# A change to a kernel

A Trainium2 kernel in raw Bass. Each change is traced through the code before it is run; then its result is given, and at the end why.

## The inputs

From the reference program:

~~~python
D_MODEL = 1024
BATCH = 1
SEQ = 512
DEPTH = 1
DEC_BATCH = 8
DEC_SEQ = 16
PAST_LEN = 512
CHUNK = 64
Q_BLOCK = 128
MIX_WIDTH = D_MODEL
SB_HEADS = 8
SB_HEAD_DIM = MIX_WIDTH // 2 // SB_HEADS
SB_WIDTH = SB_HEADS * SB_HEAD_DIM
MLA_HEADS = 8
MLA_NOPE_DIM = 64
MLA_ROPE_DIM = 32
MLA_V_DIM = (MIX_WIDTH - SB_WIDTH) // MLA_HEADS
MLA_WIDTH = MLA_HEADS * MLA_V_DIM
MLA_Q_RANK = 384
MLA_KV_RANK = 256
MLA_QK_DIM = MLA_NOPE_DIM + MLA_ROPE_DIM
MLA_SCALE = MLA_QK_DIM ** -0.5
ROPE_BASE = 10000.0
IN_SPLITS = (SB_WIDTH, 2 * SB_WIDTH, 3 * SB_WIDTH,
             3 * SB_WIDTH + MLA_Q_RANK, 3 * SB_WIDTH + MLA_Q_RANK + MLA_KV_RANK)
IN_WIDTH = 3 * SB_WIDTH + MLA_Q_RANK + MLA_KV_RANK + MLA_ROPE_DIM
PEER_HEADS = 8
PEER_N_KEYS = 128
PEER_N_EXPERTS = PEER_N_KEYS * PEER_N_KEYS
PEER_KEY_DIM = 256
PEER_HALF = PEER_KEY_DIM // 2
PEER_TOPK = 16
PEER_TOKEN_BLOCK = 256
ADA_SCALE = 0.5
NORM_EPS = 1e-6
kernel_name = 'sb_mla_peer_streaming_encoder_step'
def setup_inputs(seed: int = 0) -> dict:
    key = jax.random.key(seed)
    ks = iter(jax.random.split(key, 40))
    f32 = jnp.float32
    def nrm(shape, scale):
        return jax.random.normal(next(ks), shape, f32) * scale
    def gain(shape):
        return 1.0 + 0.02 * jax.random.normal(next(ks), shape, f32)
    L, D = DEPTH, D_MODEL
    return {
        'x_prompt': nrm((BATCH, SEQ, D), 1.0),
        'x_sample': nrm((DEC_BATCH, DEC_SEQ, D), 1.0),
        'c_prompt': nrm((BATCH, D), 1.0),
        'c_sample': nrm((DEC_BATCH, D), 1.0),
        'cache_sb_k': nrm((L, DEC_BATCH, PAST_LEN, SB_HEADS, SB_HEAD_DIM), 1.0),
        'cache_sb_v': nrm((L, DEC_BATCH, PAST_LEN, SB_HEADS, SB_HEAD_DIM), 1.0),
        'cache_mla_ckv': nrm((L, DEC_BATCH, PAST_LEN, MLA_KV_RANK), 1.0),
        'cache_mla_krope': nrm((L, DEC_BATCH, PAST_LEN, MLA_ROPE_DIM), 1.0),
        'w_ada': nrm((L, D, 6 * D), ADA_SCALE * D ** -0.5),
        'b_ada': nrm((L, 6 * D), 0.01),
        'g_mix_pre': gain((L, D)),
        'g_mix_post': gain((L, D)),
        'g_ffn_pre': gain((L, D)),
        'g_ffn_post': gain((L, D)),
        'w_in': nrm((L, D, IN_WIDTH), D ** -0.5),
        'g_q_lat': gain((L, MLA_Q_RANK)),
        'g_kv_lat': gain((L, MLA_KV_RANK)),
        'w_uq': nrm((L, MLA_Q_RANK, MLA_HEADS * MLA_QK_DIM), MLA_Q_RANK ** -0.5),
        'w_uk': nrm((L, MLA_KV_RANK, MLA_HEADS, MLA_NOPE_DIM), MLA_KV_RANK ** -0.5),
        'w_uv': nrm((L, MLA_KV_RANK, MLA_HEADS, MLA_V_DIM), MLA_KV_RANK ** -0.5),
        'g_sb_out': gain((L, SB_WIDTH)),
        'g_mla_out': gain((L, MLA_WIDTH)),
        'w_out': nrm((L, MIX_WIDTH, D), MIX_WIDTH ** -0.5),
        'w_peer_q': nrm((L, D, PEER_HEADS * PEER_KEY_DIM), D ** -0.5),
        'sub_keys_1': nrm((L, PEER_N_KEYS, PEER_HALF), PEER_HALF ** -0.5),
        'sub_keys_2': nrm((L, PEER_N_KEYS, PEER_HALF), PEER_HALF ** -0.5),
        'u_experts': nrm((L, PEER_N_EXPERTS, D), D ** -0.5),
        'v_experts': nrm((L, PEER_N_EXPERTS, D), 1.0),
    }
def setup_inputs(seed=0):
    import zlib
    import numpy as np
    out = dict(_drawn_inputs(seed))
    spreads = {}
    factors = {'g_ffn_post': 8.0, 'g_q_lat': 2.751}
    for name, (base, spread) in spreads.items():
        noise = np.random.default_rng([zlib.crc32(name.encode()), seed]).standard_normal(out[name].shape)
        drawn = base * np.exp(spread * noise) if base else spread * noise
        out[name] = jnp.asarray(drawn.astype(out[name].dtype))
    for name, factor in factors.items():
        out[name] = (out[name] * factor).astype(out[name].dtype)
    return out
~~~

## The kernel

This version passes the check below. Parts that the changes do not touch are left out, as marked.

~~~python
import math
from contextlib import ExitStack
import numpy as np
import concourse.bass as bass
from concourse import mybir
F32 = mybir.dt.float32
U32 = mybir.dt.uint32
BF16 = mybir.dt.bfloat16
F32R = mybir.dt.float32r
ALU = mybir.AluOpType
ACT = mybir.ActivationFunctionType
AX_X = mybir.AxisListType.X
P = 128
D = 1024
KD = D // P
# ... lines 16 to 20 left out
N = SEQ + NSEQ * STEP
NT = N // P
PT = SEQ // P
HALF = N // 2
GT = 2
DT = NT - GT
DN = DT * P
CHUNK = 64
H = 8
HD = 64
# ... lines 31 to 35 left out
QK = HD + ROPE
LAT = QR + KVR + ROPE
INW = 3 * SBW + LAT
NKEYS = 128
TOPK = 16
# ... lines 41 to 49 left out
HI, LO = 0, 1
# ... lines 51 to 67 left out
def constant_table():
    t = np.zeros((P, NCONST), np.float32)
    def put(name, a):
        at, n = CCOL[name]
# ... lines 72 to 90 left out
class Step:
    def __init__(self, eng, sem, at=0):
        self.eng, self.sem, self.n = eng, sem, at
# ... lines 94 to 99 left out
def build(nc, A):
# ... lines 101 to 103 left out
    def sb(name, kb, shape, dt=F32):
        return nc.alloc_sbuf_tensor_at(name, shape, dt, offset=BASE + int(kb * KB))
    def run(phase):
        mine = {}
        def sem(name):
            if name not in mine:
                mine[name] = nc.alloc_semaphore(name)
            return mine[name]
        phase(nc, A, env | {"sem": sem, "env": env})
        nc.clear_and_free_semaphores(list(mine.values()))
        nc.all_engine_barrier()
    with ctx:
        PS = ctx.enter_context(nc.psum_tensor("PS", [P, 8, 512], F32))
# ... lines 117 to 124 left out
        stat = sb("stat", 8.65625, [P, 8, 16])
# ... lines 126 to 128 left out
        env = dict(locals())
# ... lines 130 to 133 left out
def phase_condition_and_project(nc, A, env):
    sb, sem, PS, ident = (env[k] for k in ("sb", "sem", "PS", "ident"))
    const, vecT, adaT, coef, stat, cT, x, hT = (env[k] for k in ("const", "vecT", "adaT", "coef", "stat", "cT", "x", "hT"))
# ... lines 137 to 140 left out
    win = [[sb(f"win_{'hl'[s]}{i}", 102 + 32 * i + 16 * s, [P, KD * SBW], F32R) for s in (HI, LO)] for i in range(2)]
# ... lines 142 to 149 left out
    junk = sb("junk", 203, [P, D])
# ... lines 151 to 180 left out
    with nc.Block() as block:
# ... lines 182 to 218 left out
        def _(act):
# ... lines 220 to 224 left out
            for t in range(NT):
# ... lines 226 to 228 left out
                act.activation(junk[:], x[:, t, :], ACT.Square, accum_out=stat[:, 0, t:t + 1]).then_inc(x_sq, 1)
            act.wait_ge(x_rstd, 1)
            act.activation(stat[:, 1, 0:NT], stat[:, 1, 0:NT], ACT.Sqrt).then_inc(x_sqrt, 1)
            act.wait_ge(x_rstd, 2)
            def normed(t):
                if t >= 2:
                    act.wait_ge(xT_psum, 2 * (t - 1))
                act.activation(xn[t % 2][:], x[:, t, :], ACT.Copy, scale=stat[:, 2, t:t + 1]).then_inc(xn_ready, 1)
            def upper(t):
                cols = slice(t * P, (t + 1) * P)
                act.wait_ge(hT_ready, 2 * (t + 1))
                act.activation(hin[HI][:, :, cols], hT[:, :, cols], ACT.Copy).then_inc(h_hi, 1)
            def keys(t):
# ... lines 242 to 252 left out
            def upper_columns(g, i=0):
# ... lines 254 to 258 left out
                act.activation(win[g % 2][HI][:, half(g, i)], raw[:, half(g, i)], ACT.Copy).then_inc(w_hi, 1)
# ... lines 260 to 365 left out
        def _(dve):
# ... lines 367 to 377 left out
            dve.tensor_scalar(stat[:, 1, 0:NT], stat[:, 0, 0:NT], 1.0 / D, EPS, ALU.mult, ALU.add).then_inc(x_rstd, 1)
            dve.wait_ge(x_sqrt, 1)
            dve.reciprocal(stat[:, 2, 0:NT], stat[:, 1, 0:NT]).then_inc(x_rstd, 1)
# ... lines 381 to 383 left out
            dve.tensor_tensor(adaT[:, 0:m, :], PS[:, 2, 0:m * NC_].rearrange("p (m c) -> p m c", c=NC_),
                              vecT[:, VROW["b_ada"]:VROW["b_ada"] + m].unsqueeze(2).broadcast_to((P, m, NC_)), ALU.add).then_inc(ada_ready, 1)
            dve.wait_ge(ada_ready, 1)
            dve.tensor_scalar(coef[:, 0], adaT[:, SC1:SC1 + KD, :], 1.0, None, ALU.add).then_inc(ada_ready, 1)
# ... lines 388 to 395 left out
            def lower(t):
                cols = slice(t * P, (t + 1) * P)
                dve.wait_ge(h_hi, t + 1)
                dve.tensor_tensor(hin[LO][:, :, cols], hT[:, :, cols], hin[HI][:, :, cols], ALU.subtract).then_inc(h_lo, 1)
# ... lines 400 to 426 left out
def modulate(dve, step, out, psum, scale, shift, t, b, done):
# ... lines 428 to 438 left out
    dve.tensor_tensor(dst, dst, h, ALU.add).then_inc(done, 1)
def phase_latents(nc, A, env):
    sb, sem, PS, C, ident = (env[k] for k in ("sb", "sem", "PS", "C", "ident"))
    vecT, stat, lat, junk, qT = (env[k] for k in ("vecT", "stat", "lat", "junk", "qT"))
    CQ, CK = QR // P, KVR // P
# ... lines 444 to 486 left out
    with nc.Block() as block:
# ... lines 488 to 512 left out
        def _(act):
            for t in range(NT):
                for j, (a, b) in enumerate(((nq, nkv), (nkv, nrope))):
                    if t + j:
                        act.wait_ge(l_sq, 2 * t + j)
                    act.activation(junk[:, 0:b - a], lat[:, t, a:b], ACT.Square, accum_out=stat[:, 3 + j, t:t + 1]).then_inc(l_sq, 1)
            act.wait_ge(l_var, 2)
            act.activation(stat[:, 3:5, 0:NT], stat[:, 3:5, 0:NT], ACT.Sqrt).then_inc(l_sqrt, 1)
            act.wait_ge(l_rstd, 1)
            for t in range(NT):
                act.activation(lat[:, t, nq:nkv], lat[:, t, nq:nkv], ACT.Copy, scale=stat[:, 5, t:t + 1]).then_inc(qn_ready, 1)
# ... lines 524 to 615 left out
        def _(dve):
            step = Step(dve, l_step)
            dve.wait_ge(l_sq, 2 * NT)
            dve.tensor_scalar(stat[:, 3, 0:NT], stat[:, 3, 0:NT], 1.0 / QR, EPS, ALU.mult, ALU.add).then_inc(l_var, 1)
            dve.tensor_scalar(stat[:, 4, 0:NT], stat[:, 4, 0:NT], 1.0 / KVR, EPS, ALU.mult, ALU.add).then_inc(l_var, 1)
# ... lines 621 to 629 left out
            dve.reciprocal(stat[:, 5:7, 0:NT], stat[:, 3:5, 0:NT]).then_inc(l_rstd, 1)
# ... lines 631 to 668 left out
def phase_prompt_attention(nc, A, env):
    sb, sem, PS, C, ident = (env[k] for k in ("sb", "sem", "PS", "C", "ident"))
    stat, qz, kT, vt, qmT, kmT, vm = (env[k] for k in ("stat", "qz", "kT", "vt", "qmT", "kmT", "vm"))
# ... lines 672 to 687 left out
    S = {n: sem("pa_" + n) for n in names}
    ROUNDS = [(i, hp) for i in range(PT) for hp in range(H // 2)]
    R = len(ROUNDS)
# ... lines 691 to 693 left out
    with nc.Block() as block:
# ... lines 695 to 709 left out
        def _(act):
# ... lines 711 to 720 left out
            def softmax(r):
# ... lines 722 to 725 left out
                for j in range(2):
                    act.activation(pr[:, j, 0:w], PS[:, 2 + j, 0:w], ACT.Exp, bias=peak[:, j:j + 1], scale=MLA_SCALE,
                                   accum_out=total[:, j:j + 1]).then_inc(S["p_exp"], 1)
# ... lines 729 to 809 left out
        def _(dve):
# ... lines 811 to 824 left out
            def weights(r):
# ... lines 826 to 833 left out
                dve.scalar_tensor_tensor(out=t1[:, :, 0:w], in0=PS[:, 0:2, 0:w], scalar=0.0, in1=t1[:, :, 0:w],
                                         op0=ALU.max, op1=ALU.add).then_inc(S["soft"], 1)
            weights(0)
            for r, (i, hp) in enumerate(ROUNDS):
# ... lines 838 to 842 left out
                for j in range(2):
                    rev = (lambda b: b[:, j, last::-1])
                    dve.tensor_tensor_scan(rev(t2), C["ones"][:, 0:1].broadcast_to((P, w)), rev(t1), 0.0, ALU.mult, ALU.add).then_inc(S["tail"], 1)
# ... lines 846 to 853 left out
            dve.wait_ge(S["ada_psum"], R)
            dve.tensor_tensor(adaT[:, 2 * KD:NM, :], rest.rearrange("p (m c) -> p m c", c=NC_),
                              vecT[:, 2 * KD:NM].unsqueeze(2).broadcast_to((P, NREST, NC_)), ALU.add).then_inc(S["ada_ready"], 1)
            dve.wait_ge(S["ada_ready"], 1)
            dve.tensor_scalar(coef[:, 1], adaT[:, SC2:SC2 + KD, :], 1.0, None, ALU.add).then_inc(S["coef_step"], 1)
# ... lines 859 to 862 left out
def phase_sample_attention(nc, A, env):
    sb, sem, PS, C, ident = (env[k] for k in ("sb", "sem", "PS", "C", "ident"))
    stat, qT, kT, qmT, ckvT, krT, qabsT, osT, omT = (env[k] for k in ("stat", "qT", "kT", "qmT", "ckvT", "krT", "qabsT", "osT", "omT"))
    KBLK, CQ, CK = PAST // P, SBW // P, KVR // P
# ... lines 867 to 888 left out
    S = {n: sem("sa_" + n) for n in names}
    IN = {n: [sem(f"sa_{n}{i}") for i in range(2)] for n in ("kc_in", "vc_in", "cc_in", "kr_in", "new_in")}
    turn = [S["turn0"], S["turn1"]]
    KV, OWN = CQ + CK + 1, 4
    PER = OWN + KV
# ... lines 894 to 933 left out
    with nc.Block() as block:
        @block.sync
        def _(sp):
# ... lines 937 to 951 left out
            with sp.Fori(1, NSEQ // 2) as it:
                for e in range(2):
                    sp.wait_ge(S["turned"], it * (2 * PER) + ((e - 2) * PER + KV))
# ... lines 955 to 960 left out
        def _(pool):
# ... lines 962 to 968 left out
            def body(pair, e, more, caches):
# ... lines 970 to 974 left out
                pool.tensor_tensor(t2[:, new], t2[:, new], C["new_drop"], ALU.add).then_inc(S["logit_kept"], 1)
            loop(pool, body)
        @block.scalar
        def _(act):
# ... lines 979 to 992 left out
            def softmax(b):
                act.wait_ge(S["s_bias"], b + 1)
                act.activation(pr[:], s, ACT.Exp, bias=peak, scale=MLA_SCALE, accum_out=total).then_inc(S["p_exp"], 1)
# ... lines 996 to 1021 left out
        def _(pe):
# ... lines 1023 to 1027 left out
            def cache_pieces(e, count, ns, bank_of, before):
                for n in ns:
                    bank = bank_of(n)
                    if n < CQ:
                        src, arrived, rows, width = kc[e], "kc_in", P, slice(n * P, (n + 1) * P)
                    elif n < CQ + CK:
                        src, arrived, rows, width = cc[e], "cc_in", P, slice((n - CQ) * P, (n - CQ + 1) * P)
                    else:
                        src, arrived, rows, width = kr[e], "kr_in", QK, slice(0, QK)
# ... lines 1037 to 1042 left out
            def scores(b):
# ... lines 1044 to 1055 left out
                pe.matmul(s_new, qrot[:], wide(krT[:, bass.ds(b * STEP, STEP)]), start=False, stop=True).then_inc(S["s_psum"], 1)
# ... lines 1057 to 1095 left out
            for h in range(H):
                rows = slice((h % 2) * HD, (h % 2 + 1) * HD)
# ... lines 1098 to 1102 left out
        def _(dve):
            def copy(dst, src):
                return dve.tensor_copy(dst, src)
            def queries(b):
                for j in range(2):
                    rows = slice(j * HD, (j + 1) * HD)
# ... lines 1109 to 1112 left out
                dve.tensor_copy(qabs[:].rearrange("p c (h q) -> p c h q", q=STEP), qabsT[:, :, :, bass.ds(b * STEP, STEP)]).then_inc(S["q_ready"], 1)
# ... lines 1114 to 1119 left out
            def weights(b, weights_turned):
# ... lines 1121 to 1125 left out
                dve.scalar_tensor_tensor(out=t1[:], in0=z, scalar=0.0, in1=t1[:], op0=ALU.max, op1=ALU.add).then_inc(S["soft"], 1)
# ... lines 1127 to 1133 left out
                dve.tensor_tensor_scan(t2[:, ::-1], C["ones"][:, 0:1].broadcast_to((P, KEYS)), t1[:, ::-1], 0.0, ALU.mult, ALU.add).then_inc(S["tail"], 1)
# ... lines 1135 to 1139 left out
            def body(pair, e, more, caches):
# ... lines 1141 to 1148 left out
                for j in range(2):
                    rows = slice(j * HD, (j + 1) * HD)
# ... lines 1151 to 1156 left out
def phase_merge(nc, A, env):
    sb, sem, PS, C, ident = (env[k] for k in ("sb", "sem", "PS", "C", "ident"))
    vecT, adaT, coef, stat, x, hT, osT, omT = (env[k] for k in ("vecT", "adaT", "coef", "stat", "x", "hT", "osT", "omT"))
# ... lines 1160 to 1167 left out
    junk = sq[:].rearrange("p c n -> p (c n)")[:, 0:D]
# ... lines 1169 to 1172 left out
    S = {n: sem("mg_" + n) for n in names}
    wout_in = [sem(f"mg_wout_in{k}") for k in range(2)]
    wq_in = nc.alloc_semaphore("wq_in")
# ... lines 1176 to 1179 left out
    with nc.Block() as block:
# ... lines 1181 to 1196 left out
        def _(act):
            for g, (o, _) in enumerate(groups):
                act.activation(sq[:, g * CW:(g + 1) * CW, :], o[:], ACT.Square).then_inc(S["squared"], 1)
# ... lines 1200 to 1204 left out
            act.activation(stat[:, 0, 0:2 * NT], stat[:, 0, 0:2 * NT], ACT.Sqrt).then_inc(S["g_sqrt"], 1)
            act.wait_ge(S["g_rstd"], 1)
            def attention_half(t):
                act.wait_ge(S["oa_psum"], t + 1)
                act.activation(y[:, t, :].rearrange("p (b n) -> p b n", b=2), PS[:, 0:2, :], ACT.Copy,
                               scale=stat[:, 1, 2 * t:2 * t + 1]).then_inc(S["ya_ready"], 1)
            def mean_square(src, row, t, ready, count, squared, var, sqrt):
# ... lines 1212 to 1214 left out
                act.activation(junk, src, ACT.Square, accum_out=stat[:, row, t:t + 1]).then_inc(S[squared], 1)
                act.wait_ge(S[var], t + 1)
                act.activation(stat[:, row, t:t + 1], stat[:, row, t:t + 1], ACT.Sqrt).then_inc(S[sqrt], 1)
            attention_half(0)
            for t in range(NT):
# ... lines 1220 to 1224 left out
                act.activation(xn[t % 2][:], x[:, t, :], ACT.Copy, scale=stat[:, 5, t:t + 1]).then_inc(S["xn_ready"], 1)
# ... lines 1226 to 1228 left out
        def _(pe):
# ... lines 1230 to 1238 left out
            pe.wait_ge(S["squared"], 2)
# ... lines 1240 to 1246 left out
            def project(t):
                for g, (o, _) in enumerate(groups):
# ... lines 1249 to 1253 left out
                    else:
                        pe.wait_ge(S[("ya_ready", "y_ready")[g]], t)
# ... lines 1256 to 1277 left out
        def _(dve):
# ... lines 1279 to 1286 left out
            dve.wait_ge(S["squared"], 2)
# ... lines 1288 to 1292 left out
            dve.tensor_scalar(stat[:, 0, 0:2 * NT], PS[:, 0, 0:2 * NT], 1.0 / SBW, EPS, ALU.mult, ALU.add).then_inc(S["g_var"], 1)
            dve.wait_ge(S["g_sqrt"], 1)
            dve.reciprocal(stat[:, 1, 0:2 * NT], stat[:, 0, 0:2 * NT]).then_inc(S["g_rstd"], 1)
            dve.wait_ge(S["g_rstd"], 1)
            def factor(row, t, squared, var, sqrt, done):
                dve.wait_ge(S[squared], t + 1)
                dve.tensor_scalar(stat[:, row, t:t + 1], stat[:, row, t:t + 1], 1.0 / D, EPS, ALU.mult, ALU.add).then_inc(S[var], 1)
                dve.wait_ge(S[sqrt], t + 1)
                dve.reciprocal(stat[:, row + 1, t:t + 1], stat[:, row, t:t + 1]).then_inc(S[done], 1)
# ... lines 1302 to 1305 left out
            for t in range(NT):
# ... lines 1307 to 1309 left out
                dve.scalar_tensor_tensor(out=v, in0=PS[:, 2:4, :], scalar=stat[:, 1, 2 * t + 1:2 * t + 2], in1=v,
                                         op0=ALU.mult, op1=ALU.add).then_inc(S["y_ready"], 1)
# ... lines 1312 to 1318 left out
                dve.tensor_tensor(x[:, t, :], x[:, t, :], y[:, t, :], ALU.add).then_inc(S["x1_ready"], 1)
# ... lines 1320 to 1323 left out
def phase_keys(nc, A, env):
    sb, sem, PS, C, ident = (env[k] for k in ("sb", "sem", "PS", "C", "ident"))
# ... lines 1326 to 1329 left out
    SHORT = TOPK // 2
# ... lines 1331 to 1343 left out
    eidx = sb("eidx", 14.5, [P, GT, H * TOPK], U32)
    egate = sb("egate", 15.5, [P, GT, H * TOPK])
    htok = sb("htok", 122, [P, GT, D])
# ... lines 1347 to 1352 left out
    S = {n: sem("pk_" + n) for n in names}
    sk_in = sem("pk_sk_in")
    with nc.Block() as block:
# ... lines 1356 to 1360 left out
        def _(act):
# ... lines 1362 to 1379 left out
            for n in range(2 * GT):
                t, b = divmod(n, 2)
                act.wait_ge(S["h_psum"], n + 1)
                act.activation(htok[:, t, b * 512:(b + 1) * 512], PS[:, b, :], ACT.Copy).then_inc(S["h_turned"], 1)
# ... lines 1384 to 1390 left out
        def _(pe):
# ... lines 1392 to 1428 left out
            pe.wait_ge(S["gates"], 1)
            for t in range(DT):
                if t >= 2:
                    pe.wait_ge(S[f"sel_ready{t % 2}"], t // 2)
                for i in range(3):
                    mm = pe.transpose(PS[:, 6 + t % 2, i * P:(i + 1) * P], pick[:, GT + t, i, :], ident)
                mm.then_inc(S["sel_psum"], 1)
        @block.vector
        def _(dve):
# ... lines 1438 to 1441 left out
            def top16(values, width, out, index, rows):
                spare = rest[:, 0:NQ * width].rearrange("p (m e) -> p m e", m=NQ)
                for m in rows:
                    step(dve.max(out[:, m, 0:8], values[:, m, :]))
                step.wait()
                for m in rows:
                    step(dve.max_index(index[:, m, 0:8], out[:, m, 0:8], values[:, m, :]))
                    step(dve.match_replace(spare[:, m, :], out[:, m, 0:8], values[:, m, :], NEG))
                step.wait()
                for m in rows:
                    step(dve.max(out[:, m, 8:16], spare[:, m, :]))
                step.wait()
                for m in rows:
                    ins = dve.max_index(index[:, m, 8:16], out[:, m, 8:16], spare[:, m, :])
                return ins
            for t in range(NT):
                for g in range(4):
                    dve.wait_ge(S["s_ready"], 4 * t + g + 1)
                    ins = top16(sc[t % 2], NKEYS, top, topi, range(4 * g, 4 * g + 4))
# ... lines 1461 to 1465 left out
                step(dve.tensor_tensor(cand[:, :, 0:TOPK], one[:, :, 0:1].broadcast_to((P, H, TOPK)), two, ALU.add))
                rows = cand[:, :, TOPK:TOPK + (SHORT - 1) * SHORT].rearrange("p h (a b) -> p h a b", b=SHORT)
                step(dve.tensor_tensor(rows, one[:, :, 1:SHORT].unsqueeze(3).broadcast_to((P, H, SHORT - 1, SHORT)),
                                       two[:, :, 0:SHORT].unsqueeze(2).broadcast_to((P, H, SHORT - 1, SHORT)), ALU.add))
                sync(dve.tensor_tensor(cand[:, :, NCAND - SHORT:], one[:, :, SHORT:], two[:, :, 0:1].broadcast_to((P, H, SHORT)), ALU.add))
# ... lines 1471 to 1477 left out
                dve.tensor_tensor(pick[:, t, 2, :].rearrange("p (h k) -> p h k", h=H), best[:], peak.unsqueeze(2).broadcast_to((P, H, TOPK)),
                                  ALU.subtract).then_inc(S["ranked"], 1)
                sync(dve.tensor_scalar(work[:, 0, :], work[:, 0, :], -1.0, 0.0, ALU.add, ALU.max))
                by_head = (lambda ap: ap.rearrange("p (h k) -> p h k", h=H))
                sync(dve.scalar_tensor_tensor(out=rank[:, :, 0, :], in0=by_head(place[:]), scalar=float(SHORT - (NCAND - SHORT)), in1=by_head(work[:, 0, :]),
                                              op0=ALU.add, op1=ALU.max))
                sync(dve.tensor_scalar(by_head(work[:, 0, :]), rank[:, :, 0, :], 1.0, float(SHORT), ALU.min, ALU.mult))
                sync(dve.scalar_tensor_tensor(out=by_head(work[:, 1, :]), in0=rank[:, :, 0, :], scalar=float(SHORT), in1=by_head(work[:, 0, :]),
                                              op0=ALU.mult, op1=ALU.add))
                sync(dve.tensor_tensor(work[:, 1, :], place[:], work[:, 1, :], ALU.subtract))
                sync(dve.tensor_scalar(rank[:, :, 1, :], by_head(work[:, 1, :]), 0.0, None, ALU.max))
                sync(dve.tensor_tensor(hot[:].rearrange("p n k m -> p (n k) m"),
                                       rank[:].rearrange("p h i k -> p (h i k)").unsqueeze(2).broadcast_to((P, NQ * TOPK, TOPK)),
                                       C["slot"].unsqueeze(1).broadcast_to((P, NQ * TOPK, TOPK)), ALU.is_equal))
                sync(dve.tensor_tensor(hot[:], hot[:], topf[:].unsqueeze(2).broadcast_to((P, NQ, TOPK, TOPK)), ALU.mult))
                src = hot
                for half in halves:
                    w = half.shape[3]
                    sync(dve.tensor_tensor(half[:], src[:, :, :, 0:w], src[:, :, :, w:2 * w], ALU.add))
                    src = half
                pairs = src[:].rearrange("p (h i) k m -> p h i k m", i=2)
                for i in range(2):
                    step(dve.tensor_tensor(by_head(pick[:, t, i, :]), pairs[:, :, i, :, 0], pairs[:, :, i, :, 1], ALU.add))
                step.wait()
            dve.wait_ge(S["gate_exp"], 1)
            gate = pick[:, :, 2, :].rearrange("p t (h k) -> p t h k", h=H)
            totals = total.rearrange("p (t h) -> p t h", h=H)
            sync(dve.tensor_reduce(totals, gate, AX_X, ALU.add))
            sync(dve.reciprocal(total, total))
            dve.tensor_tensor(gate, gate, totals.unsqueeze(3).broadcast_to((P, NT, H, TOPK)), ALU.mult).then_inc(S["gates"], 1)
            dve.wait_ge(S["gates"], 1)
            dve.tensor_copy(egate[:], pick[:, 0:GT, 2, :])
            number = work[:].rearrange("p i n -> p (i n)").rearrange("p (t n) -> p t n", t=GT)
            sync(dve.scalar_tensor_tensor(out=number, in0=pick[:, 0:GT, 0, :], scalar=float(NKEYS), in1=pick[:, 0:GT, 1, :],
                                          op0=ALU.mult, op1=ALU.add))
            dve.tensor_copy(eidx[:], number)
            for t in range(0, DT, 2):
# ... lines 1515 to 1520 stand in the diff
    stage = [sb(f"stage{i}", 138 + 32 * i, [P, NKEYS, TB]) for i in range(2)]
    G = 4
    first = [sb(f"first{i}", 66 + 2 * i, [P, G, NKEYS]) for i in range(G)]
    second = [sb(f"second{i}", 74 + 2 * i, [P, G, NKEYS]) for i in range(G)]
# ... lines 1525 to 1531 stand in the diff
    env["env"].update(gates_stored=stored)
    BLOCKS, INNER = DN // TB, TB // (G * G)
    PB = INNER * G
    def loop(eng, body, edge=None):
        def groups(pair, e, i, last):
            for g in range(G):
                body(pair * (2 * PB) + i * G + (e * PB + g), g, e, i * (G * G) + g * G, pair * (2 * TB) + i * (G * G) + (e * TB + g * G),
                     last and g == G - 1)
        def block_of_tokens(pair, e, last):
            if edge:
                edge(pair, e)
            with eng.Fori(0, INNER - int(last)) as i:
                groups(pair, e, i, False)
            if last:
                groups(pair, e, INNER - 1, True)
        with eng.Fori(0, BLOCKS // 2 - 1) as pair:
            for e in range(2):
                block_of_tokens(pair, e, False)
        for e in range(2):
            block_of_tokens(BLOCKS // 2 - 1, e, e == 1)
    with nc.Block() as block:
        @block.sync
# ... lines 1554 to 1569 stand in the diff
                dve.wait_ge(S["hot_used"], n + 1)
                dve.tensor_tensor(first[g][:, 0:G - 1, :], C["iota"].unsqueeze(1).broadcast_to((P, G - 1, NKEYS)),
                                  sel[:, 0, bass.ds(token, G - 1)].unsqueeze(2).broadcast_to((P, G - 1, NKEYS)), ALU.is_equal
                                  ).then_inc(S["marked"], 1)
                col = bass.ds(token + (G - 1), 1)
                dve.tensor_scalar(first[g][:, G - 1, :], C["iota"], sel[:, 0, col], sel[:, 2, col], ALU.is_equal, ALU.mult)
                dve.tensor_tensor(second[g][:], C["iota"].unsqueeze(1).broadcast_to((P, G, NKEYS)),
                                  sel[:, 1, bass.ds(token, G)].unsqueeze(2).broadcast_to((P, G, NKEYS)), ALU.is_equal
                                  ).then_inc(S["hot_ready"], 1)
            loop(dve, body)
        @block.tensor
        def _(pe):
            pe.sem_inc(S["hot_used"], G)
            def body(n, g, e, at, token, last):
                pe.wait_ge(S["hot_ready"], n + 1)
                pe.wait_ge(S["weighed"], n + 1)
                pe.wait_ge(S["table_ready"], n + 1)
                for j in range(G):
                    mm = pe.matmul(PS[:, g, j * NKEYS:(j + 1) * NKEYS], second[g][:, j, :], first[g][:, j, :], start=True, stop=True)
                mm.then_inc(S["hot_used"], 1)
            loop(pe, body)
        @block.scalar
        def _(act):
            act.sem_inc(S["table_ready"], G)
            for e in range(2):
                act.sem_inc(stored[e], 16)
            def edge(pair, e):
                act.wait_ge(stored[e], pair * 16 + 16)
            def weigh(n, g, token):
                act.wait_ge(S["marked"], n + 1)
                for j in range(G - 1):
                    ins = act.activation(first[g][:, j, :], first[g][:, j, :], ACT.Copy, scale=sel[:, 2, bass.ds(token + j, 1)])
                ins.then_inc(S["weighed"], 1)
            def body(n, g, e, at, token, last):
# ... lines 1604 to 1653 stand in the diff
    def result(t):
        return vacc[:, t, :].rearrange("p (b n) -> p b n", b=2) if t < GT else dense_result(t)
    def quads(eng, body):
        body(0, True, False)
        with eng.Fori(1, NQUAD - 1) as i:
            body(i, False, False)
        body(NQUAD - 1, False, True)
    with nc.Block() as block:
        @block.sync
        def _(sp):
            def body(i, first, last):
                for q in range(QUAD):
                    if not first:
# ... lines 1667 to 1680 stand in the diff
            body(0, True, False)
            gates(0, 1, True)
            with sp.Fori(0, NQUAD // 2 - 1) as j:
                for e in range(2):
                    body(j * 2 + (e + 1), False, False)
                    gates(j * 2 + (e + 1), e, False)
# ... lines 1687 to 1713 stand in the diff
                    pool.wait_ge(g_in[e], 16 * (q // (2 * QUAD) + 1))
                act_by_block = gl[q % 2][:].rearrange("p (b n) -> p b n", n=TB)
                pool.tensor_tensor(act_by_block, act_by_block, gt[e][:, :, c, :], ALU.mult).then_inc(S["weighed"], 1)
        @block.scalar
        def _(act):
            def turned(q, b):
                act.wait_ge(S["uT_psum"], 2 * q + b + 1)
                act.activation(uT[q % 2][HI][:, 4 * b:4 * b + 4, :], PS[:, 0, :].rearrange("p (k n) -> p k n", k=4), ACT.Copy
                               ).then_inc(S["uT_hi"], 1)
            def activated(g):
                t, hd = divmod(g, H)
# ... lines 1725 to 1733 stand in the diff
                    activated(gelu_in[q])
                act.wait_ge(v_in[q % 2], 16 * (q // 2 + 1))
                if q >= 2:
                    act.wait_ge(S["f_psum"], q - 1)
                act.activation(v[q % 2][HI][:], vraw[q % 2][:], ACT.Copy).then_inc(S["v_hi"], 1)
                act.wait_ge(S["s_psum"], q + 1)
                if q >= 2:
                    act.wait_ge(S["a_lo"], q - 1)
                act.activation(gl[q % 2][:], PS[:, 1, 0:DN], ACT.Gelu).then_inc(S["gelu"], 1)
                if q + 1 < NCH:
# ... lines 1744 to 1760 stand in the diff
                if b == 0 and not (first and q < UR):
                    pe.wait_ge(u_in[q % UR], i * 16 + 16 * (q // UR))
                if not first_of_all:
                    pe.wait_ge(S["uT_lo"], i * (2 * QUAD) + 2 * q + b)
                for j in range(4):
                    k = 4 * b + j
                    mm = pe.transpose(PS[:, 0, j * P:(j + 1) * P], u[q % UR][:, k * P:(k + 1) * P], ident)
                mm.then_inc(S["uT_psum"], 1)
            def hidden(i, q, fresh):
                if not fresh:
                    pe.wait_ge(S["gelu"], i * QUAD + q)
                for k in range(KD):
                    if k % (KD // 2) == 0:
                        pe.wait_ge(S["uT_lo"], i * (2 * QUAD) + 2 * q + 1 + k // (KD // 2))
                    for w, m in PASSES:
                        mm = pe.matmul(PS[:, 1, 0:DN], uT[q % 2][w][:, k, :], h[m][:, k, :],
                                       start=k == 0 and (w, m) == PASSES[0], stop=k == KD - 1 and (w, m) == PASSES[-1])
                mm.then_inc(S["s_psum"], 1)
            def outputs(i, q, fresh, final):
                pe.wait_ge(S["v_lo"], i * QUAD + q + 1)
                pe.wait_ge(S["a_lo"], i * QUAD + q + 1)
                for t in range(DT):
                    for w in (HI, LO):
                        for b in range(2):
                            for m in (HI, LO) if w == HI else (HI,):
                                mm = pe.matmul(PS[:, 2 + 2 * t + b, :], a[q % 2][w][:, t * P:(t + 1) * P], v[q % 2][m][:, b * 512:(b + 1) * 512],
                                               start=fresh and (w, m) == (HI, HI), stop=final and w == LO)
                mm.then_inc(S["f_psum"], 1)
            def body(i, first, last):
                if first:
                    turn(0, 0, 0, True, True)
                    turn(0, 0, 1, True)
                for q in range(QUAD):
                    more = not (last and q == QUAD - 1)
                    if more:
                        turn(i, q + 1, 0, first)
                    hidden(i, q, first and q == 0)
                    if more:
                        turn(i, q + 1, 1, first)
                    if not (first and q == 0):
                        outputs(i - 1 if q == 0 else i, (q - 1) % QUAD, first and q == 1, False)
                if last:
                    outputs(i, QUAD - 1, False, True)
            quads(pe, body)
        @block.vector
        def _(dve):
            def turned(q, b):
                dve.wait_ge(S["uT_hi"], 2 * q + b + 1)
                dve.tensor_tensor(uT[q % 2][LO][:, 4 * b:4 * b + 4, :], PS[:, 0, :].rearrange("p (k n) -> p k n", k=4),
                                  uT[q % 2][HI][:, 4 * b:4 * b + 4, :], ALU.subtract).then_inc(S["uT_lo"], 1)
            def gathered(n):
                kind, k = steps[n]
                t, j = divmod(k, H * TOPK)
                row = rows[n % R]
                if kind == "u":
                    dve.wait_ge(row_in[n % R], 16 * (n // R + 1))
                    dve.scalar_tensor_tensor(out=row[:], in0=row[:], scalar=1.0, in1=htok[:, t, :], op0=ALU.mult, op1=ALU.mult,
                                             accum_out=dots[:, t, j:j + 1]).then_inc(S["dotted"], 1)
                    return
                if k % TOPK == 0:
                    g = k // TOPK
                    head = slice(j, j + TOPK)
                    dve.wait_ge(S["dot_gelu"], g + 1)
                    dve.tensor_tensor(egate[:, t, head], egate[:, t, head], dots[:, t, head], ALU.mult).then_inc(S["weight"], 1)
                    dve.wait_ge(S["weight"], g + 1)
                dve.wait_ge(row_in[n % R], 16 * (n // R + 1))
                if j == 0:
                    dve.tensor_scalar(vacc[:, t, :], row[:], egate[:, t, j:j + 1], None, ALU.mult).then_inc(S["summed"], 1)
                else:
# ... lines 1830 to 1848 stand in the diff
                if q + 1 < NCH:
                    turned(q + 1, 0)
                gathered(PER * q)
                gathered(PER * q + 1)
                dve.wait_ge(S["v_hi"], q + 1)
                dve.tensor_tensor(v[q % 2][LO][:], vraw[q % 2][:], v[q % 2][HI][:], ALU.subtract).then_inc(S["v_lo"], 1)
                if q + 1 < NCH:
                    turned(q + 1, 1)
                gathered(PER * q + 2)
# ... lines 1858 to 1864 stand in the diff
        "w_uk", "w_uv", "g_sb_out", "g_mla_out", "w_out", "w_peer_q", "sub_keys_1", "sub_keys_2", "u_experts", "v_experts"]
_OUTS = [("y_p", (1, SEQ, D)), ("y_s", (NSEQ, STEP, D)),
         ("sbk_p", (1, 1, SEQ, H, HD)), ("sbv_p", (1, 1, SEQ, H, HD)), ("ckv_p", (1, 1, SEQ, KVR)), ("kr_p", (1, 1, SEQ, ROPE)),
         ("sbk_s", (1, NSEQ, STEP, H, HD)), ("sbv_s", (1, NSEQ, STEP, H, HD)), ("ckv_s", (1, NSEQ, STEP, KVR)),
         ("kr_s", (1, NSEQ, STEP, ROPE))]
def declare(nc, arrays):
    dram = {}
    for name in _INS + ["table"]:
        a = arrays[name]
        dram[name] = nc.dram_tensor(f"in_{name}", a.shape, mybir.dt.from_np(a.dtype), kind="ExternalInput").ap()
    for name, shape in _OUTS:
        dram[name] = nc.dram_tensor(f"out_{name}", shape, F32, kind="ExternalOutput").ap()
    dram["gates"] = nc.dram_tensor("gates", (N // TB, NKEYS, NKEYS, TB), F32).ap()
    return dram
def kernel(**inputs):
    import numpy as _np
    import concourse.bacc as _bacc
    from concourse.bass_utils import run_bass_kernel_spmd as _run
# ... lines 1883 to 1888 left out
~~~

## The check

Each version is built for the chip and then run in the instruction-level simulator with its race detector on. The run must end, and the outputs must be finite and agree with the reference within bounds. A version can fail by a data race, a semaphore race, a deadlock, NaN or inf, wrong values, a read of memory that it has not written, or a refusal by the build. The simulator fills memory that was never written with NaN and refuses most reads of bytes that still belong to an earlier tile.

## Change 1, to the kernel above

~~~diff
--- before.py
+++ after.py
@@ -1515,6 +1515,23 @@
                 dve.wait_ge(S["sel_psum"], t + 1)
                 dve.tensor_copy(sel[:, :, t * P:(t + 1) * P], PS[:, 6, 0:3 * P].rearrange("p (i n) -> p i n", i=3)).then_inc(S["sel_ready0"], 1)
 TB = 64
+PARTS = 4
+SLOTS = GT * H * TOPK
+LAG = 2 * TOPK
+AHEAD = 3
+def gather_order():
+    steps = [("u", k) for k in range(LAG)]
+    for k in range(SLOTS):
+        steps.append(("v", k))
+        if k + LAG < SLOTS:
+            steps.append(("u", k + LAG))
+    return steps
+def gather(pool, A, eidx, steps, rows, row_in, n):
+    kind, k = steps[n]
+    t, j = divmod(k, H * TOPK)
+    slot = n % len(rows)
+    pool.indirect_dma_start(out=rows[slot][:], out_offset=None, in_=A["u_experts" if kind == "u" else "v_experts"][0],
+                            in_offset=bass.IndirectOffsetOnAxis(ap=eidx[:, t, j:j + 1], axis=0)).then_inc(row_in[slot], 16)
 def phase_gates(nc, A, env):
     sb, sem, PS, C, sel = (env[k] for k in ("sb", "sem", "PS", "C", "sel"))
     hT = env["hT"]
@@ -1525,7 +1542,14 @@
     h = [sb("h_hi", 82, [P, KD, DN], F32R), sb("h_lo", 94, [P, KD, DN], F32R)]
     dense = hT[:, :, GT * P:N]
     u = [sb(f"u{i}", 106 + 4 * i, [P, D]) for i in range(4)]
-    env["env"].update(h=h, u=u)
+    vraw = [sb(f"vraw{i}", 46 + 4 * i, [P, D]) for i in range(2)]
+    rows = [sb(f"rows{i}", at, [P, D]) for i, at in enumerate((54, 58, 62, 10, 203, 176, 180, 184, 188, 192, 196))]
+    v_in = [nc.alloc_semaphore(f"v_in{i}") for i in range(2)]
+    row_in = [nc.alloc_semaphore(f"row_in{i}") for i in range(len(rows))]
+    parts = [nc.alloc_semaphore(f"gates_part{i}") for i in range(PARTS)]
+    steps = gather_order()
+    eidx = env["eidx"]
+    env["env"].update(h=h, u=u, vraw=vraw, rows=rows, v_in=v_in, row_in=row_in, steps=steps, gates_parts=parts)
     h_split, u_in = sem("gt_h_split"), sem("gt_u_in")
     S = {n: sem("gt_" + n) for n in "marked hot_ready weighed hot_used table_ready".split()}
     stored = [nc.alloc_semaphore(f"gates_stored{i}") for i in range(2)]
@@ -1554,16 +1578,25 @@
         def _(sp):
             for i in range(len(u)):
                 sp.dma_start(u[i][:], A["u_experts"][0, i * P:(i + 1) * P, :]).then_inc(u_in, 16)
-            with sp.Fori(0, BLOCKS // 2) as pair:
-                for e in range(2):
-                    sp.wait_ge(S["table_ready"], pair * (2 * PB) + (e + 1) * PB + G)
-                    sp.dma_start(A["gates"][pair * 2 + e], stage[e][:]).then_inc(stored[e], 16)
+            sp.wait_ge(h_split, 2)
+            for i in range(2):
+                sp.dma_start(vraw[i][:], A["v_experts"][0, i * P:(i + 1) * P, :]).then_inc(v_in[i], 16)
+            for b in range(BLOCKS - 1):
+                sp.wait_ge(S["table_ready"], (b + 1) * PB + G)
+                sp.dma_start(A["gates"][b], stage[b % 2][:]).then_inc(stored[b % 2], 16)
+            sp.wait_ge(S["table_ready"], BLOCKS * PB + G)
+            for i in range(PARTS):
+                keys = slice(i * NKEYS // PARTS, (i + 1) * NKEYS // PARTS)
+                sp.dma_start(A["gates"][BLOCKS - 1, :, keys, :], stage[1][:, keys, :]).then_inc(parts[i], 16)
             sp.wait_ge(u_in, 16 * len(u))
         @block.gpsimd
         def _(pool):
             pool.tensor_copy(h[0][:], dense).then_inc(h_split, 1)
             pool.wait_ge(h_split, 1)
             pool.tensor_tensor(h[1][:], dense, h[0][:], ALU.subtract).then_inc(h_split, 1)
+            pool.wait_ge(h_split, 2)
+            for n in range(AHEAD):
+                gather(pool, A, eidx, steps, rows, row_in, n)
         @block.vector
         def _(dve):
             def body(n, g, e, at, token, last):
@@ -1604,50 +1637,41 @@
                 if not last:
                     weigh(n + 1, (g + 1) % G, token + G)
                 act.wait_ge(S["hot_used"], n + G + 1)
-                act.activation(stage[e][:, :, bass.ds(at, G)].rearrange("p i n -> p n i"), PS[:, g, :].rearrange("p (n i) -> p n i", n=G),
+                act.activation(stage[e][:, :, bass.ds(at, G)], PS[:, g, :].rearrange("p (n i) -> p i n", n=G),
                                ACT.Copy).then_inc(S["table_ready"], 1)
             weigh(0, 0, 0)
             loop(act, body, edge)
 def phase_experts(nc, A, env):
     sb, sem, PS, ident = (env[k] for k in ("sb", "sem", "PS", "ident"))
     x, h, u, gffn, stat = (env[k] for k in ("x", "h", "u", "gffn", "stat"))
-    eidx, egate, htok = (env[k] for k in ("eidx", "egate", "htok"))
+    eidx, egate, htok, vraw, rows, v_in, row_in, steps = (env[k] for k in ("eidx", "egate", "htok", "vraw", "rows", "v_in", "row_in", "steps"))
     NCH = NEXP // P
     QUAD = 4
     NQUAD = NCH // QUAD
     BLK = DN // TB
     UR = len(u)
     assert UR == QUAD
-    uT = [[sb(f"uT_{'hl'[s]}{i}", 46 + 8 * i + 4 * s, [P, KD, P], F32R) for s in (HI, LO)] for i in range(2)]
+    uT = [[sb(f"uT_{'hl'[s]}{i}", 138 + 8 * i + 4 * s, [P, KD, P], F32R) for s in (HI, LO)] for i in range(2)]
     vacc = sb("vacc", 130, [P, GT, D])
-    vraw = [sb(f"vraw{i}", 138 + 4 * i, [P, D]) for i in range(2)]
-    v = [[sb(f"v_{'hl'[s]}{i}", 146 + 8 * i + 4 * s, [P, D], F32R) for s in (HI, LO)] for i in range(2)]
-    a = [[sb(f"a_{'hl'[s]}{i}", 162 + 3 * i + 1.5 * s, [P, DN], F32R) for s in (HI, LO)] for i in range(2)]
-    gl = [sb(f"gl{i}", 168 + 1.5 * i, [P, DN]) for i in range(2)]
-    gt = [sb(f"gt{i}", 171 + 6 * i, [P, BLK, QUAD, TB]) for i in range(2)]
-    EARLY = (10, 62, 66, 70, 74, 78, 203)
-    rows = [sb(f"rows{i}", at, [P, D]) for i, at in enumerate(EARLY + (183, 187, 191, 195, 199))]
+    v = [[sb(f"v_{'hl'[s]}{i}", 66 + 8 * i + 4 * s, [P, D], F32R) for s in (HI, LO)] for i in range(2)]
+    gt = [sb(f"gt{i}", 154 + 6 * i, [P, BLK, QUAD, TB]) for i in range(2)]
+    gl = [sb(f"gl{i}", 166 + 1.5 * i, [P, DN]) for i in range(2)]
+    a = [[sb(f"a_{'hl'[s]}{i}", 170 + 3 * i + 1.5 * s, [P, DN], F32R) for s in (HI, LO)] for i in range(2)]
     R = len(rows)
+    LATE = 5
     dots = sb("dots", 16.5, [P, GT, H * TOPK])
-    y = [sb(f"yo{i}", 106 + 4 * i, [P, D]) for i in range(2)]
-    junk = sb("ej", 114, [P, D])
+    y = [vacc[:, t, :] for t in range(GT)] + [sb(f"yo{i}", 106 + 4 * i, [P, D])[:] for i in range(DT)]
+    junk = htok[:, 0, :]
     names = ("uT_psum uT_hi uT_lo s_psum gelu weighed a_hi a_lo v_hi v_lo f_psum f_sq f_var f_sqrt f_rstd scaled "
              "y_ready dotted dot_gelu weight summed").split()
     S = {n: sem("ex_" + n) for n in names}
     u_in = [sem(f"ex_u_in{i}") for i in range(UR)]
-    v_in, g_in = ([sem(f"ex_{n}_in{i}") for i in range(2)] for n in "vg")
-    row_in = [sem(f"ex_row_in{i}") for i in range(R)]
-    y_out = [sem(f"ex_y_out{i}") for i in range(2)]
+    g_in = [sem(f"ex_g_in{i}") for i in range(2)]
+    y_out = sem("ex_y_out")
     y_dram = [A["y_p"][0, t * P:(t + 1) * P, :] for t in range(PT)] + [A["y_s"].rearrange("b q d -> (b q) d")]
-    SLOTS = GT * H * TOPK
-    LAG = 2 * TOPK
-    steps = [("u", k) for k in range(LAG)]
-    for k in range(SLOTS):
-        steps.append(("v", k))
-        if k + LAG < SLOTS:
-            steps.append(("u", k + LAG))
     PER = len(steps) // NCH
     assert PER * NCH == len(steps)
+    first_done = steps.index(("v", H * TOPK - 1)) // PER + 1
     gelu_in = {steps.index(("u", TOPK * g + TOPK - 1)) // PER + 1: g for g in range(SLOTS // TOPK)}
     def dense_result(t):
         return PS[:, 2 + 2 * (t - GT):4 + 2 * (t - GT), :]
@@ -1667,14 +1691,19 @@
                         sp.wait_ge(S["uT_psum"], i * (2 * QUAD) + 2 * (q + 1 - UR))
                         sp.dma_start(u[q][:], A["u_experts"][0, bass.ds(i * (QUAD * P) + q * P, P), :]).then_inc(u_in[q], 16)
                     if first and q == 0:
-                        for stored in env["gates_stored"]:
-                            sp.wait_ge(stored, 16 * (BLK // 2 + 1))
+                        sp.wait_ge(env["gates_stored"][0], 16 * (BLK // 2 + 1))
+                        sp.wait_ge(env["gates_stored"][1], 16 * (BLK // 2))
+                        sp.wait_ge(env["gates_parts"][0], 16)
                         sp.dma_start(gt[0][:], A["gates"][0:BLK, :, 0:QUAD, :].rearrange("b p c n -> p b c n")).then_inc(g_in[0], 16)
-                    if not (first and q < 2):
-                        sp.wait_ge(S["v_lo"], i * QUAD + q - 1)
+                    if first and q < 2:
+                        continue
+                    sp.wait_ge(S["v_lo"], i * QUAD + q - 1)
                     sp.dma_start(vraw[q % 2][:], A["v_experts"][0, bass.ds(i * (QUAD * P) + q * P, P), :]).then_inc(v_in[q % 2], 16)
             def gates(i, e, first):
-                if not first:
+                if first:
+                    for part in env["gates_parts"][1:]:
+                        sp.wait_ge(part, 16)
+                else:
                     sp.wait_ge(S["weighed"], i * QUAD)
                 sp.dma_start(gt[e][:], A["gates"][0:BLK, :, bass.ds(i * QUAD + QUAD, QUAD), :].rearrange("b p c n -> p b c n")
                              ).then_inc(g_in[e], 16)
@@ -1687,27 +1716,23 @@
             body(NQUAD - 1, False, True)
             for t in range(NT):
                 sp.wait_ge(S["y_ready"], t + 1)
-                sp.dma_start(y_dram[t], y[t % 2][:]).then_inc(y_out[t % 2], 16)
-            sp.wait_ge(y_out[0], 16 * 3)
-            sp.wait_ge(y_out[1], 16 * 2)
+                sp.dma_start(y_dram[t], y[t]).then_inc(y_out, 16)
+            sp.wait_ge(y_out, 16 * NT)
         @block.gpsimd
         def _(pool):
-            def gather(n):
-                kind, k = steps[n]
-                if n == len(EARLY):
-                    for stored in env["gates_stored"]:
-                        pool.wait_ge(stored, 16 * (BLK // 2 + 1))
+            def fetch(n):
+                if n == LATE:
+                    for part in env["gates_parts"]:
+                        pool.wait_ge(part, 16)
                 if n >= R:
                     was, w = steps[n - R]
                     pool.wait_ge(S["dotted" if was == "u" else "summed"], w + 1)
-                t, j = divmod(k, H * TOPK)
-                pool.indirect_dma_start(out=rows[n % R][:], out_offset=None, in_=A["u_experts" if kind == "u" else "v_experts"][0],
-                                        in_offset=bass.IndirectOffsetOnAxis(ap=eidx[:, t, j:j + 1], axis=0)).then_inc(row_in[n % R], 16)
-            for n in range(R - PER):
-                gather(n)
+                gather(pool, A, eidx, steps, rows, row_in, n)
+            for n in range(AHEAD, R - PER):
+                fetch(n)
             for q in range(NCH):
                 for n in range(PER * q + R - PER, min(PER * (q + 1) + R - PER, len(steps))):
-                    gather(n)
+                    fetch(n)
                 e, c = divmod(q % (2 * QUAD), QUAD)
                 pool.wait_ge(S["gelu"], q + 1)
                 if c == 0:
@@ -1725,9 +1750,26 @@
                 act.wait_ge(S["dotted"], TOPK * (g + 1))
                 cols = dots[:, t, hd * TOPK:(hd + 1) * TOPK]
                 act.activation(cols, cols, ACT.Gelu).then_inc(S["dot_gelu"], 1)
+            def squared(t):
+                if t < GT:
+                    act.wait_ge(S["summed"], (t + 1) * H * TOPK)
+                else:
+                    act.wait_ge(S["f_psum"], NCH)
+                if t:
+                    act.wait_ge(S["f_sq"], t)
+                act.activation(junk.rearrange("p (b n) -> p b n", b=2), result(t), ACT.Square, accum_out=stat[:, 0, t:t + 1]
+                               ).then_inc(S["f_sq"], 1)
+            def rooted(t):
+                act.wait_ge(S["f_var"], t + 1)
+                act.activation(stat[:, 0, t:t + 1], stat[:, 0, t:t + 1], ACT.Sqrt).then_inc(S["f_sqrt"], 1)
+            act.wait_ge(env["gates_stored"][0], 16 * (BLK // 2 + 1))
             turned(0, 0)
             turned(0, 1)
             for q in range(NCH):
+                if q == first_done:
+                    squared(0)
+                if q == first_done + 1:
+                    rooted(0)
                 if q + 1 < NCH:
                     turned(q + 1, 0)
                 if q in gelu_in:
@@ -1744,17 +1786,9 @@
                     turned(q + 1, 1)
                 act.wait_ge(S["weighed"], q + 1)
                 act.activation(a[q % 2][HI][:], gl[q % 2][:], ACT.Copy).then_inc(S["a_hi"], 1)
-            for t in range(NT):
-                if t < GT:
-                    act.wait_ge(S["summed"], (t + 1) * H * TOPK)
-                else:
-                    act.wait_ge(S["f_psum"], NCH)
-                if t:
-                    act.wait_ge(S["f_sq"], t)
-                act.activation(junk[:].rearrange("p (b n) -> p b n", b=2), result(t), ACT.Square, accum_out=stat[:, 0, t:t + 1]
-                               ).then_inc(S["f_sq"], 1)
-                act.wait_ge(S["f_var"], t + 1)
-                act.activation(stat[:, 0, t:t + 1], stat[:, 0, t:t + 1], ACT.Sqrt).then_inc(S["f_sqrt"], 1)
+            for t in range(1, NT):
+                squared(t)
+                rooted(t)
         @block.tensor
         def _(pe):
             def turn(i, q, b, first, first_of_all=False):
@@ -1830,19 +1864,18 @@
                     dve.wait_ge(S["summed"], k)
                     dve.scalar_tensor_tensor(out=vacc[:, t, :], in0=row[:], scalar=egate[:, t, j:j + 1], in1=vacc[:, t, :],
                                              op0=ALU.mult, op1=ALU.add).then_inc(S["summed"], 1)
-            def finish(t):
+            def variance(t):
                 dve.wait_ge(S["f_sq"], t + 1)
                 dve.tensor_scalar(stat[:, 0, t:t + 1], stat[:, 0, t:t + 1], 1.0 / D, EPS, ALU.mult, ALU.add).then_inc(S["f_var"], 1)
+            def finish(t):
                 dve.wait_ge(S["f_sqrt"], t + 1)
                 dve.reciprocal(stat[:, 1, t:t + 1], stat[:, 0, t:t + 1]).then_inc(S["f_rstd"], 1)
                 dve.wait_ge(S["f_rstd"], t + 1)
-                if t >= 2:
-                    dve.wait_ge(y_out[t % 2], 16 * (t // 2))
-                dve.scalar_tensor_tensor(out=y[t % 2][:].rearrange("p (b n) -> p b n", b=2), in0=result(t), scalar=stat[:, 1, t:t + 1],
+                dve.scalar_tensor_tensor(out=y[t].rearrange("p (b n) -> p b n", b=2), in0=result(t), scalar=stat[:, 1, t:t + 1],
                                          in1=gffn[:, int(t >= PT), :].rearrange("p (b n) -> p b n", b=2),
                                          op0=ALU.mult, op1=ALU.mult).then_inc(S["scaled"], 1)
                 dve.wait_ge(S["scaled"], t + 1)
-                dve.tensor_tensor(y[t % 2][:], y[t % 2][:], x[:, t, :], ALU.add).then_inc(S["y_ready"], 1)
+                dve.tensor_tensor(y[t], y[t], x[:, t, :], ALU.add).then_inc(S["y_ready"], 1)
             turned(0, 0)
             turned(0, 1)
             for q in range(NCH):
@@ -1858,7 +1891,12 @@
                 gathered(PER * q + 3)
                 dve.wait_ge(S["a_hi"], q + 1)
                 dve.tensor_tensor(a[q % 2][LO][:], gl[q % 2][:], a[q % 2][HI][:], ALU.subtract).then_inc(S["a_lo"], 1)
-            for t in range(NT):
+                if q == first_done:
+                    variance(0)
+                if q == first_done + 1:
+                    finish(0)
+            for t in range(1, NT):
+                variance(t)
                 finish(t)
 _INS = ["x_prompt", "x_sample", "c_prompt", "c_sample", "cache_sb_k", "cache_sb_v", "cache_mla_ckv", "cache_mla_krope",
         "w_ada", "b_ada", "g_mix_pre", "g_mix_post", "g_ffn_pre", "g_ffn_post", "w_in", "g_q_lat", "g_kv_lat", "w_uq",
~~~

### Trace

1. The diff, hunk by hunk.
- Module level: adds `PARTS`, `SLOTS`, `LAG`, `AHEAD`, `gather_order`, `gather`.
- phase_gates allocation: `vraw` at 46 and 50, eleven `rows`, and the semaphores `v_in`, `row_in`, `parts`.
- SP and Pool in phase_gates: v loads, a static store loop, the last block stored in four parts, three early gathers.
- ACT in phase_gates: the `stage` write takes its dims in another order.
- phase_experts allocation: uT 138, v 66, gt 154, gl 166, a 170; `y` becomes vacc plus three `yo`; `junk` becomes `htok[:, 0, :]`.
- SP, Pool: waits split over `gates_stored` and `gates_parts`; `y_out` becomes one semaphore.
- ACT, DVE: tile 0's square, root and finish move into the q loop at `first_done` and `first_done + 1`.

2. Constants. N = 640 (five y tiles), GT = 2, DT = 3, DN = 384, BLOCKS = 6, INNER = 4, PB = 16. SLOTS = 256, so there are 512 steps; NCH = 128 and PER = 4, so the assert holds. R = 11.

3. Do the early loads land on live bytes in phase_gates? `vraw` covers 46 to 54 KB and rows 0 to 2 cover 54 to 66. `first` begins at 66, `second` ends at 82, h covers 82 to 106, u 106 to 122, htok 122 to 130, stage 138 to 202. The lines giving the addresses of hT, sel and x are left out. hT is 8·640·4 bytes = 20 KB, the same size as 46 to 66, and both the SP loads and the Pool gathers stand behind `wait_ge(h_split, 2)`. The second Pool instruction waits for `h_split` 1 before issue, so value 2 means both reads of `dense` are complete. The old experts phase already wrote 46 to 66 (uT and a row), so those bytes hold nothing that phase needs afterwards. No printed line conflicts.

4. Who writes eidx before the gathers? phase_keys does, with `dve.tensor_copy(eidx[:], number)`, ahead of the barrier in `run`. It sits at 14.5 KB; row 3 (10 to 14) does not reach it. The name is read from `env`, as phase_experts already read it.

5. Do the semaphores survive the phase? `v_in`, `row_in` and `parts` come from `nc.alloc_semaphore`, not from `sem`, so `clear_and_free_semaphores(list(mine.values()))` leaves them alone. DMAs in flight across the barrier keep their counters.

6. Store loop. `table_ready` starts at 4. Block b waits for (b+1)·16+4: 20 for b=0, 68 for b=3, 84 for b=4; the last part waits for 100 = 4+96, the total. ACT's `edge` for pair 2, e=1 needs `stored[1]` 48 = 16 (its own `sem_inc`) + blocks 1 and 3. For e=0 at pair 2, 48 = 16 + blocks 0 and 2. Each side's store is complete before that stage is written again, so no two stores of one counter overlap. Final values: `stored[0]` 64 and `stored[1]` 48.

7. Does phase_experts wait for those values? `16 * (BLK // 2 + 1)` = 64 for e=0 and `16 * (BLK // 2)` = 48 for e=1. The counts agree. gt[0] reads chunks 0 to 3 of all blocks; in block 5 these keys lie in part 0 (keys 0 to 31), which is waited for. gt[1] and the later loads come after parts 1 to 3 are waited for as well. Every DRAM read follows its write.

8. New tensors over `stage`. stage[0] is 138 to 170: uT 138 to 154, gt 154 to 166 (6 KB each), gl 166 to 169. ACT waits for `gates_stored[0]` 64 before `turned(0, 0)`; DVE's low half follows `uT_hi`; SP waits for the same 64 before filling gt. Pool's writes to gl follow `gelu`.

stage[1] is 170 to 202, 8 KB per part: part 0 is 170 to 178, part 1 178 to 186. `a` takes 170 to 176. Could ACT write a[0] while a part is being read? The first `a` write waits for `weighed` 1, which Pool raises after `g_in[0]` 16, and that DMA was issued after `gates_parts[0]` 16 and `stored[1]` 48. Only part 0 reads 170 to 176, so the chain covers it.

Rows 5 to 10 take 176 to 200. Row 5 straddles no `a` byte, and `if n == LATE` waits for all four parts before n = 5. As n rises in order, later rows follow.

9. v at 66 to 82 lies on `first` and `second`, whose engine users all end before the barrier. DMAs did not touch them.

10. Gather ring. Pool issues 0 to 2 in phase_gates, then 3 to 6, then at q=0 n = 7 to 10, none needing a release. At q=1 n = 11 to 14 wait for steps 0 to 3, which DVE handles in its q=0 trip before its `a_hi` wait. At a middle q, n = 4q+7 to 4q+10 need steps 4q-4 to 4q-1, trip q-1 of DVE; that trip needs rows through 4q-1, while Pool had issued through 4q+6. The last trips are capped by `len(steps)`. DVE waits `16 * (n // R + 1)` on `row_in[n % R]`, matching `slot = n % len(rows)` and one gather in flight per slot.

11. v loads. The first two bring `v_in[0]` and `v_in[1]` to 16, which ACT awaits at q = 0 and 1. `continue` stands after the gt[0] load and skips only the v load. At q=2 SP waits `v_lo` 1 and raises `v_in[0]` to 32, ACT's value for q=2. No count is lost.

12. Early finish of tile 0. ("v", 127) is at index 32+254 = 286; 286//4 = 71, so first_done = 72. ACT at q=72 waits `summed` 128, from DVE's trip 71 at `gathered(PER * q + 2)`, ahead of that trip's `a_hi` wait. It needs nothing from ACT's trip 72. DVE ends trip 72 with `variance(0)` (f_sq 1, given at ACT's start of 72); ACT starts trip 73 with `rooted(0)` (f_var 1); DVE ends trip 73 with `finish(0)` (f_sqrt 1). No cycle. Later `t` starts at 1, so waits of t+1 still match.

13. Is `junk` free then? htok tile 0 is read by the u steps k below 128; ("u", 127) follows ("v", 95). ACT had already waited `dotted` 128 in `activated(7)`. Steps after that read htok tile 1. Later `squared(t)` calls wait `f_sq` t. So the scratch write is ordered.

14. `y[0]` is vacc tile 0, rewritten in place after f_sq 1; later v steps write only tile 1. yo 106 to 118 lies on u, and `finish(2)` follows f_psum 128 through ACT, after every PE transpose. The removed y_out waits guarded shared y buffers; now all five are separate. SP waits 80 = 5·16, the full total.

15. Operands. The `stage` write pairs [P,128,4] with PSUM viewed "p i n", the same element mapping as before; dim 0 is the partition. It is a 4-byte ScalarE read of PSUM, which the Trainium skill's PSUM page allows. Part stores have [128,32,64] on both sides.

16. Forecast. No fault was found on any printed line. The riskiest access is `a` over stage[1]; it closes with `sp.wait_ge(env["gates_parts"][0], 16)` and the 8 KB bounds of part 0. What remains is the unseen placement of hT, x and sel around 46 to 66 KB. A pass is expected.

Verdict before the run: it passes the check (chance of passing: 88 in 100).

### Result

The version passed the check. It also gave the right result on a Trainium2 chip.

## Why change 1 passed

A near version deadlocked:

~~~text
DeadlockException: Deadlock detected!
simulate(): machine quiescent with 19 timeline(s) still parked — deadlock:
  core 0 I-10391: parked on SemWait { wait: SyncWait { sync_type: semaphore, id: 121, ant_name: Some("ex_gelu"), wait_mode: sem_ge_imm, wait_value: Some(73), wait_reg: None }, receive_overhead_ns: 8 }
  core 0 I-12256: parked on SemWait { wait: SyncWait { sync_type: semaphore, id: 132, ant_name: Some("ex_f_var"), wait_mode: sem_ge_imm, wait_value: Some(1), wait_reg: None }, receive_overhead_ns: 8 }
[cut]
~~~

From that version to this one:

~~~diff
--- before.py
+++ after.py
@@ -1760,4 +1760,5 @@
                 act.activation(junk.rearrange("p (b n) -> p b n", b=2), result(t), ACT.Square, accum_out=stat[:, 0, t:t + 1]
                                ).then_inc(S["f_sq"], 1)
+            def rooted(t):
                 act.wait_ge(S["f_var"], t + 1)
                 act.activation(stat[:, 0, t:t + 1], stat[:, 0, t:t + 1], ACT.Sqrt).then_inc(S["f_sqrt"], 1)
@@ -1768,4 +1769,6 @@
                 if q == first_done:
                     squared(0)
+                if q == first_done + 1:
+                    rooted(0)
                 if q + 1 < NCH:
                     turned(q + 1, 0)
@@ -1786,4 +1789,5 @@
             for t in range(1, NT):
                 squared(t)
+                rooted(t)
         @block.tensor
         def _(pe):
@@ -1861,7 +1865,8 @@
                     dve.scalar_tensor_tensor(out=vacc[:, t, :], in0=row[:], scalar=egate[:, t, j:j + 1], in1=vacc[:, t, :],
                                              op0=ALU.mult, op1=ALU.add).then_inc(S["summed"], 1)
-            def finish(t):
+            def variance(t):
                 dve.wait_ge(S["f_sq"], t + 1)
                 dve.tensor_scalar(stat[:, 0, t:t + 1], stat[:, 0, t:t + 1], 1.0 / D, EPS, ALU.mult, ALU.add).then_inc(S["f_var"], 1)
+            def finish(t):
                 dve.wait_ge(S["f_sqrt"], t + 1)
                 dve.reciprocal(stat[:, 1, t:t + 1], stat[:, 0, t:t + 1]).then_inc(S["f_rstd"], 1)
@@ -1888,6 +1893,9 @@
                 dve.tensor_tensor(a[q % 2][LO][:], gl[q % 2][:], a[q % 2][HI][:], ALU.subtract).then_inc(S["a_lo"], 1)
                 if q == first_done:
+                    variance(0)
+                if q == first_done + 1:
                     finish(0)
             for t in range(1, NT):
+                variance(t)
                 finish(t)
 _INS = ["x_prompt", "x_sample", "c_prompt", "c_sample", "cache_sb_k", "cache_sb_v", "cache_mla_ckv", "cache_mla_krope",
~~~

The easiest place to break is the early finish of tile 0 inside the q loop. ACT and DVE each run in program order and hand values to each other, so each wait needs an increment the other can reach first. Here `squared(0)` opens ACT's trip 72 and needs only `summed` 128, from DVE's trip 71. DVE ends trip 72 with `variance(0)`, and `rooted(0)` waits for `f_var` only in ACT's trip 73. DVE's `finish(0)` then closes trip 73.

In the near version, `squared(0)` itself held `act.wait_ge(S["f_var"], t + 1)`, ahead of `turned(q + 1, 0)` in trip 72. DVE raised `f_var` inside `finish(0)`, after all of its own trip 72. That trip starts with `turned(73, 0)`, which waits for `uT_hi` 147 from the ACT trip that is stuck, and ends behind `a_hi` 73. So ACT and DVE wait on each other on every schedule.

The message prints a wait on `ex_f_var` value 1, ACT's by the code. The `ex_gelu` 73 wait is likely Pool's in trip 72, since ACT never reaches that Gelu; DVE's park is in the cut part. The line that prevents it is `if q == first_done + 1:` before `rooted(0)`. The rule comes from the code, with the message as witness.

The trace in hindsight. The forecast was right. Step 12 decided it: 286 // 4 = 71, first_done 72, and the split over trips 72 and 73 leaves no cycle, which is where the near version hung. Step 16 ranked `a` over stage[1] as the riskiest access instead; step 8 closes that by part 0's bounds (170 to 178 KB against `a` at 170 to 176). Step 3 rested partly on left-out lines for the addresses of hT, sel and x; the simulator's pass settles that open doubt for the check, and the chip run also gave the right result.

To carry over. When a handshake between two in-order engines is moved into a pipelined loop, check that no engine waits inside a trip for a value that the other raises only after needing later increments of that same trip; place the answer's wait one trip on.
